# A change to a kernel

A Trainium2 kernel in raw Bass. Each change is traced through the code before it is run; then its result is given, and at the end why.

## The inputs

From the reference program:

~~~python
D_MODEL = 1024
BATCH = 1
SEQ = 512
DEPTH = 1
HEAD_DIM = 64
FOX_HEADS = 6
FOX_WIDTH = FOX_HEADS * HEAD_DIM
POOL_GROUPS = 4
POOL_GROUP_DIM = 64
POOL_WINDOWS = (2, 4, 8, 16)
POOL_WIDTH = POOL_GROUPS * POOL_GROUP_DIM
NSA_HEADS = 6
NSA_KV_HEADS = 2
NSA_REP = NSA_HEADS // NSA_KV_HEADS
NSA_WIDTH = NSA_HEADS * HEAD_DIM
KV_WIDTH = NSA_KV_HEADS * HEAD_DIM
N_BRANCH = 3
CMP_LEN = 32
CMP_STRIDE = 16
CMP_HIDDEN = 256
SEL_BLOCK = 64
SEL_TOPN = 16
WINDOW = 512
FORCE_SCORE = 1.0e4
Q_BLOCK = 128
MIX_WIDTH = FOX_WIDTH + POOL_WIDTH + NSA_WIDTH
IN_SPLITS = (FOX_WIDTH, FOX_WIDTH, FOX_WIDTH, FOX_HEADS, POOL_WIDTH, NSA_WIDTH,
             KV_WIDTH, KV_WIDTH, KV_WIDTH, KV_WIDTH, KV_WIDTH, KV_WIDTH, NSA_HEADS * N_BRANCH)
IN_WIDTH = 3 * FOX_WIDTH + FOX_HEADS + POOL_WIDTH + NSA_WIDTH + 6 * KV_WIDTH + NSA_HEADS * N_BRANCH
MEM_LEN = 256
MEM_HEADS = 4
MEM_HEAD_DIM = D_MODEL // MEM_HEADS
N_GROUPS = 4
EXPERTS_PER_GROUP = 4
FINE_TOP_K = 2
EXPERT_FF = 512
~~~

The reference program's inputs, by name, type and shape:

~~~text
x: float32 [1, 512, 1024]
mem: float32 [1, 256, 1024]
mix_norm_g: float32 [1, 1024]
w_in: float32 [1, 1024, 2584]
fox_forget_b: float32 [1, 6]
pool_w: float32 [1, 4, 64, 64]
pool_scale: float32 [1, 256]
cmp_pe_k: float32 [1, 32, 64]
cmp_pe_v: float32 [1, 32, 64]
cmp_w1_k: float32 [1, 2048, 256]
cmp_w2_k: float32 [1, 256, 64]
cmp_w1_v: float32 [1, 2048, 256]
cmp_w2_v: float32 [1, 256, 64]
nsa_gate_b: float32 [1, 18]
w_out: float32 [1, 1024, 1024]
xattn_norm_g: float32 [1, 1024]
mem_norm_g: float32 [1, 1024]
xattn_wq: float32 [1, 1024, 1024]
xattn_wk: float32 [1, 1024, 1024]
xattn_wv: float32 [1, 1024, 1024]
xattn_wo: float32 [1, 1024, 1024]
ffn_norm_g: float32 [1, 1024]
router_coarse_w: float32 [1, 1024, 4]
router_coarse_b: float32 [1, 4]
router_fine_w: float32 [1, 1024, 16]
router_fine_b: float32 [1, 16]
exp_w_gate: float32 [1, 16, 1024, 512]
exp_w_up: float32 [1, 16, 1024, 512]
exp_w_down: float32 [1, 16, 512, 1024]
final_norm_g: float32 [1024]
~~~

## The kernel

This version passes the check below. Parts that the changes do not touch are left out, as marked.

~~~python
import concourse.bass as bass
from concourse import mybir
from contextlib import ExitStack
F32 = mybir.dt.float32
F32R = mybir.dt.float32r
BF16 = mybir.dt.bfloat16
I32 = mybir.dt.int32
ALU = mybir.AluOpType
ACT = mybir.ActivationFunctionType
AX = mybir.AxisListType
P = 128
D = 1024
KD = D // P
T = 512
NT = T // P
DH = 64
FOX_H = 6
NSA_H = 6
NSA_G = 2
NSA_R = NSA_H // NSA_G
# ... lines 21 to 26 left out
CMP_LEN, CMP_STRIDE = 32, 16
N_CMP = T // CMP_STRIDE - 1
CMP_PAD = 32
# ... lines 30 to 32 left out
MEM_H = 4
NEXP = 16
# ... lines 35 to 37 left out
KF = FF // P
EPS = 1e-6
ROUT_W = NGRP + NEXP
PIECE = 2048
RAW = 3
CPART = 1024
SPLIT = 2
MRAW, MSPLIT = 6, 3
# ... lines 46 to 52 stand in the diff
    names = ["fq", "fk", "fv", "ff", "pool", "nq", "kcm", "vcm", "ksl", "vsl", "kwn", "vwn", "gate"]
    widths = [FOX_W, FOX_W, FOX_W, FOX_H, POOL_W, NSA_W] + [KV_W] * 6 + [3 * NSA_H]
    at, out = 0, {}
# ... lines 56 to 59 left out
def build(nc, A, C, out):
    O = offsets()
    with ExitStack() as ctx:
        def sb(name, shape, dt=F32):
            return ctx.enter_context(nc.sbuf_tensor(name, shape, dt))
        def sem(name):
            return ctx.enter_context(nc.semaphore(name))
# ... lines 67 to 69 left out
        whi = sb("whi", [P, SPLIT, PIECE], F32R)
        wlo = sb("wlo", [P, SPLIT, PIECE], F32R)
        with nc.sbuf_tensor("ahi", [P, KD, T], F32R) as ahi, nc.sbuf_tensor("alo", [P, KD, T], F32R) as alo:
            pass
        s2_hi = sb("s2_hi", [P, PIECE], F32R)
        s2_lo = sb("s2_lo", [P, PIECE], F32R)
# ... lines 76 to 81 stand in the diff
        gbc = sb("gbc", [P, D])
        tok = sb("tok", [P, 4, D])
        work = sb("work", [P, 2624])
# ... lines 85 to 100 left out
        stat = sb("stat", [P, 3, 20])
        zz = sb("zz", [P, 6, NT, SMALL_W])
# ... lines 103 to 109 stand in the diff
        ltok = sb("ltok", [P, NLIST], I32)
        lwt = sb("lwt", [P, NLIST])
# ... lines 112 to 120 stand in the diff
        h3d = dram("h3d", [T + P, D])
        xod = dram("xod", [T + P, D])
        def carve(at, *shape):
            n = 1
            for s in shape:
                n *= s
            ap = arena[:, at:at + n]
            if len(shape) == 1:
                return ap, at + n
            names = "abc"[:len(shape)]
            spec = f"p ({' '.join(names)}) -> p {' '.join(names)}"
# ... lines 132 to 147 stand in the diff
        X, at = carve(0, NT, D)
        QTx, at = carve(at, KD, T)
        KTm, at = carve(at, KD, MEM)
        Vm, at = carve(at, MT, D)
        assert at <= 15040
        raw_x, at = carve(NT * D, MRAW - RAW, PIECE)
        assert at <= NT * D + KD * (T + MEM)
        H3, at = carve(NT * D + KD * (T + MEM), NT, D)
        assert at <= 15040
# ... lines 157 to 165 stand in the diff
        Pr = [work[:, 512 * b:512 * b + 512] for b in range(3)] + [tok[:, b, 0:512] for b in range(2)]
        PTr = [work[:, 1536 + 512 * b:2048 + 512 * b] for b in range(2)] \
            + [tok[:, b, 512 * c:512 * c + 512] for b, c in ((0, 1), (1, 1), (2, 0), (2, 1))]
# ... lines 169 to 171 left out
        vwT = tok[:, 3, 0:T]
# ... lines 173 to 181 left out
        Ub, Sa, Sb = (work[:, UW * b:UW * (b + 1)] for b in range(3))
        pooled = work[:, 3 * UW:3 * UW + 2 * T].rearrange("p (f t) -> p f t", f=2)
# ... lines 184 to 189 stand in the diff
        memlo = mlo[:, :].rearrange("p (k t) -> p k t", k=KD)
        xghi = mhi[:, 0:KD * CHUNK].rearrange("p (k t) -> p k t", k=KD)
        xglo = mlo[:, 0:KD * CHUNK].rearrange("p (k t) -> p k t", k=KD)
# ... lines 193 to 195 left out
        at, cut = 0, []
# ... lines 197 to 200 left out
        def cols(w, c0, n):
            return w[:, c0:c0 + n].rearrange("(k p) n -> p k n", p=P)
        win, wout = A["w_in"][0], A["w_out"][0]
# ... lines 204 to 206 left out
        KEY = {}
        def piece(key, loads, grps):
            KEY[key] = len(pieces)
            for kind, idx, c0, n, eng in grps:
                groups.append((len(pieces), kind, idx, c0, n, eng))
# ... lines 212 to 231 stand in the diff
        def quarter(key, w, b, tiles, eng):
            src = w[512 * (b % 2):512 * (b % 2 + 1), 512 * (b // 2):512 * (b // 2 + 1)]
            piece(key, [(0, src.rearrange("(k p) n -> p k n", p=P))],
# ... lines 235 to 241 left out
        for b in range(4):
            two(f"xq{b}", wq, 256 * b)
        for b in range(4):
# ... lines 245 to 250 stand in the diff
        sums = 0
        for g, x in enumerate(groups):
# ... lines 253 to 283 left out
        def evacs(g, eng):
            return sum(x[5] == eng for x in groups[:g + 1])
# ... lines 286 to 345 left out
        lo_done = sem("lo_done")
        grp_done = sem("grp_done")
        evac = {"act": sem("evac_act"), "dve": sem("evac_dve")}
# ... lines 349 to 352 left out
        rows_in = sem("rows_in")
# ... lines 354 to 369 left out
        rows_zero = sem("rows_zero")
# ... lines 371 to 378 left out
        f_done = sem("f_done")
        fhi_done = sem("fhi_done")
        flo_done = sem("flo_done")
        steps = sem("pool_steps")
# ... lines 383 to 385 left out
        cw_used = sem("cw_used")
# ... lines 387 to 391 left out
        vw_tp = sem("vw_tp")
# ... lines 393 to 399 stand in the diff
        csub_done = sem("csub_done")
# ... lines 401 to 406 left out
        dch = sem("dve_chain")
# ... lines 408 to 427 left out
        yw_done = sem("yw_done")
        xg_in = sem("xg_in")
        used = sem("moe_piece_used")
# ... lines 431 to 438 left out
        y_done = sem("y_done")
        y_out = sem("y_out")
        adds_done = sem("adds_done")
        last_copied = sem("last_list_copied")
        tok_f_done = sem("tok_f_done")
        grid_done = sem("grid_done")
        last_hot_done = sem("last_hot_done")
        y_hi_done = sem("y_hi_done")
        y_lo_done = sem("y_lo_done")
        sum_mm = sem("sum_mm")
# ... lines 449 to 455 left out
        def _(sp):
# ... lines 457 to 535 left out
            pairs = sp.value_load(etab[0:1, MAXCH:MAXCH + 1], min_val=NEXP // 2 - 1, max_val=(MAXCH - 3) // 2)
            def load_turn(j, m0, loads):
                for i, (w, e) in enumerate(loads):
                    sp.wait_ge(lo_done, 6 * (j - 2) + (ND + i + 1))
# ... lines 540 to 545 left out
            with sp.Fori(1, pairs) as h:
                load_middle(2 * h, RING)
                load_middle(2 * h + 1, MRAW)
            load_middle(2 * pairs, RING)
# ... lines 550 to 555 stand in the diff
                sp.dma_start(X[:, t, :], xo_t[t]).then_inc(x_full[t], 16)
            for t in range(NT):
                sp.wait_ge(h_done, N4 + t + 1)
                sp.dma_start(out_t[t], tok[:, t, :]).then_inc(out_done[t], 16)
# ... lines 560 to 562 left out
        def _(pool):
            pool.memset(half[:, :], -0.5).then_inc(half_set, 1)
            pool.memset(spare[:, 0:1], 0.0).then_inc(half_set, 1)
            pool.memset(zeroi[:, :], 0).then_inc(half_set, 1)
# ... lines 567 to 582 left out
            pool.dma_start(bf_stage, C["bf"]).then_inc(const2_in, 16)
            pool.dma_start(pcon[:, :, :], C["pool"]).then_inc(const2_in, 16)
# ... lines 585 to 588 left out
            pool.wait_ge(pad_done, 1)
            for g in range(4):
                lo = DH * (g % 2)
                pool.dma_start(wpool[lo:lo + DH, g // 2, lo:lo + DH], A["pool_w"][0, g]).then_inc(const2_in, 16)
            pool.dma_start(tabs[:, :], C["tabs"]).then_inc(const2_in, 16)
# ... lines 594 to 607 stand in the diff
            for t in range(NT):
                pool.wait_ge(h3_out[t], 16)
            pool.wait_ge(xo_out, 16 * NT)
            pool.wait_ge(list_done, 2)
            def copy_tokens(dst, c):
                pool.tensor_tensor(dst[0:CHUNK, :], ltok[0:CHUNK, bass.ds(c, 1)], zeroi[0:CHUNK, :], ALU.add).then_inc(steps, 1)
            def copy_weights(c):
                pool.tensor_tensor(yw[0:CHUNK, :], lwt[0:CHUNK, bass.ds(c, 1)], spare[0:CHUNK, 0:1], ALU.add)\
                    .then_inc(yw_done, 1)
            def pause():
                pool.tensor_tensor(spare[:, 1:2], spare[:, 0:1], spare[:, 0:1], ALU.add).then_inc(steps, 1)
            def gather(rows_):
                pool.indirect_dma_start(tok[0:CHUNK, 0, :], None, h3d,
                                        bass.IndirectOffsetOnAxis(ap=rows_, axis=0)).then_inc(xg_in, 16)
# ... lines 622 to 632 left out
            pairs = pool.value_load(etab[0:1, MAXCH:MAXCH + 1], min_val=NEXP // 2 - 1, max_val=(MAXCH - 3) // 2)
            turns = 2 * pairs
            def add_rows(j, n):
                copy_tokens(yidx, j - 1)
                pool.wait_ge(steps, n)
                pool.wait_ge(y_done, 2 * j)
                pause()
                add()
            with pool.Fori(1, turns) as j:
# ... lines 642 to 644 left out
                pool.wait_ge(steps, 4 * j)
                pause()
                gather(xidx[0:CHUNK, :])
# ... lines 648 to 663 stand in the diff
        @block.scalar
        def _(act):
            a = nc.scalar
            chain = [0]
            def link(ins):
                chain[0] += 1
                ins.then_inc(ach, 1)
                act.wait_ge(ach, chain[0])
            act.dma_start(ident[:, :], C["ident"]).then_inc(ident_in, 16)
# ... lines 673 to 689 left out
            def square(q, src, dst=None):
                if NT <= q < N3:
                    act.wait_ge(ntp_done, 2 * (q - 1))
                a.activation(tok[:, 2 + q % 2, :] if dst is None else dst, src, ACT.Square, accum_out=stat[:, 0, q:q + 1]).then_inc(ss_done, 1)
            def norm_hi(q, dst, t):
                for b in range(2):
                    act.wait_ge(ntp_done, 2 * q + b + 1)
                    src = ps[4 + 2 * (q % 2) + b][:, :].rearrange("p (k t) -> p k t", k=4)
                    a.activation(dst[:, 4 * b:4 * b + 4, t * P:(t + 1) * P], src, ACT.Copy).then_inc(ntp_hi, 1)
            def part_hi(i):
                if i == 0:
                    act.wait_ge(h_done, NX + NT)
                act.wait_ge(cw_in, 16 * (i + 1))
                act.wait_ge(cw_used, i)
                a.activation(cw_hi[:, :], cw_raw, ACT.Copy).then_inc(cw_hi_done, 1)
# ... lines 705 to 710 stand in the diff
                    ins = a.activation(KG[kv][64:128, g, 0:T - 1], bank[64 * g:64 * g + 64, 1:T], ACT.Copy)
                return ins
            def evacuate(n):
# ... lines 714 to 723 stand in the diff
                        ins = heads_out(Kf, 2 * idx, b, 1.0)
                    elif key in ("fq1", "fk1"):
                        kv = key == "fk1"
                        if idx == 0:
# ... lines 728 to 744 stand in the diff
                        c = 512 * (int(key[2]) // 2)
                        ins = a.activation(Vm[:, idx, c:c + 512], b[:, :], ACT.Copy)
                    else:
                        assert key[:2] == "xq"
                        ins = a.activation(QTx[:, 2 * int(key[2]) + idx, :], b[:, :], ACT.Copy,
                                           scale=(D // MEM_H) ** -0.5)
                    ins.then_inc(evac["act"], 1)
# ... lines 752 to 795 left out
            a.activation(cumr[:, 0, :], ps[5][0:FOX_H, :], ACT.Copy).then_inc(cum_done, 1)
            a.activation(cumr[:, 1, :], ps[5][0:FOX_H, :], ACT.Copy, scale=-1.0).then_inc(cum_done, 1)
            for n in range(4, KEY["out0"]):
                if n > 4:
                    dense(n)
                key = ORDER[n]
                if key in ("fk0", "nq1"):
                    kv = int(key == "nq1")
                    act.wait_ge(cw_used, 4 * kv + 4)
                    act.wait_ge(bf_done, 1)
                    a.activation(gsum[:, kv, :], ps[6 + kv][64:64 + NB, 0:CMP_HID], ACT.Copy).then_inc(gpart_done, 1)
                    act.wait_ge(gsum_done, kv + 1)
# ... lines 808 to 821 stand in the diff
                        v = Pc[:, :, NSA_R * b:NSA_R * (b + 1), :]
                        a.activation(v, v, ACT.Exp).then_inc(cexp_done, 1)
            act.wait_ge(const2_in, 16 * N_CONST2)
            for f in range(2):
                act.wait_ge(mix_mm, f + 1)
                a.activation(ahi[:, 3 + f, :], ps[6 + f][:, :], ACT.Copy, scale=pscale[:, f, :]).then_inc(mix_hi, 1)
            act.wait_ge(vw_tp, 1)
            a.activation(Vw[:, :, :], ps[5][:, :].rearrange("p (t n) -> p t n", t=NT), ACT.Copy).then_inc(vwT_done, 1)
            def attention(ph):
                for k in range(ph.steps):
# ... lines 832 to 841 left out
                    if ph.has(u):
                        i, kind, h, nb = ph.units[u]
# ... lines 844 to 930 left out
            def y_out_half(b, n_used, bank=4):
                act.wait_ge(used, n_used)
                a.activation(tok[0:CHUNK, 2, 512 * b:512 * b + 512], ps[bank + b][0:CHUNK, :], ACT.Copy,
                             scale=yw[0:CHUNK, :]).then_inc(y_done, 1)
# ... lines 935 to 944 left out
            pairs = act.value_load(etab[0:1, MAXCH:MAXCH + 1], min_val=NEXP // 2 - 1, max_val=(MAXCH - 3) // 2)
            def turn(h, r, last):
                at, j = MRAW * r, 2 * h + (1 + r)
                base = RING * h + (at + 4)
# ... lines 949 to 956 left out
                if not last:
# ... lines 958 to 976 stand in the diff
        @block.vector
        def _(dve):
# ... lines 979 to 984 left out
            def link(ins):
                dve.wait_ge(dch, mark(ins))
            link(v.memset(wpool[:, :, :], 0.0))
# ... lines 988 to 994 stand in the diff
            def split(n):
                dve.wait_ge(hi_done, n + 1)
                v.tensor_tensor(wlo[:, n % SPLIT, :], raw[:, n % RAW, :], whi[:, n % SPLIT, :].bitcast(F32),
                                ALU.subtract).then_inc(lo_done, 1)
            def split_expert(m, h=None):
                n = ND + m + 1
                dve.wait_ge(hi_done, n if h is None else RING * h + n)
                hi, lo = moe_split(m)
                v.tensor_tensor(lo, moe_raw(m), hi.bitcast(F32), ALU.subtract).then_inc(lo_done, 1)
            def by_lane(ap):
                return ap.rearrange("t (q k) -> t q k", k=KD)
            def norm(q, src, dst=None):
# ... lines 1007 to 1011 left out
                v.scalar_tensor_tensor(dst, src, stat[:, 2, q:q + 1], gain, ALU.mult, ALU.mult).then_inc(h_done, 1)
            def norm_lo(q, dst, hi, t):
                for b in range(2):
# ... lines 1015 to 1017 left out
                    v.tensor_tensor(dst[sl], src, hi[sl].bitcast(F32), ALU.subtract).then_inc(ntp_lo, 1)
            def part_lo(i):
                dve.wait_ge(cw_hi_done, i + 1)
                v.tensor_tensor(cw_lo[:, :], cw_raw, cw_hi[:, :].bitcast(F32), ALU.subtract).then_inc(cw_lo_done, 1)
            def pool_tile(f, bank):
                v.tensor_copy(Ub[:, 16:UW], bank[:, :]).then_inc(evac["dve"], 1)
                dve.wait_ge(evac["dve"], f + 1)
                lo_w = POOL_WINDOWS[2 * f]
                src, dst = Ub, Sa
                width = 1
                spans = {}
                while width < POOL_WINDOWS[2 * f + 1]:
# ... lines 1030 to 1046 left out
            def compress_blocks(kv):
# ... lines 1048 to 1052 left out
                for g in range(NSA_G):
# ... lines 1054 to 1056 left out
                    for b, s in enumerate((a0, a1)):
                        pe_b = pe2[:, kv, 8 * b:8 * b + 8].unsqueeze(2).to_broadcast([P, 8, N_CMP])
                        ins = v.tensor_tensor(Fb[:, 8 * b:8 * b + 8, g, :], s, pe_b, ALU.add)
                        if (g, b) == (1, 1):
                            ins.then_inc(f_done, 1)
            def compress_lo(kv):
# ... lines 1063 to 1068 stand in the diff
                    _, kind, idx, c0, w, eng = groups[g]
                    if idx not in only:
                        continue
                    if eng != "dve":
# ... lines 1073 to 1079 stand in the diff
                        if key == "out1":
                            dve.wait_ge(x_full[idx], 32)
                        v.tensor_tensor(X[:, idx, c:c + 512], b[:, :], X[:, idx, c:c + 512], ALU.add)\
                            .then_inc(evac["dve"], 1)
# ... lines 1084 to 1134 left out
            for n in range(3, KEY["out0"]):
# ... lines 1136 to 1147 left out
                if ORDER[n] in ("fk0", "nq1"):
                    kv = int(ORDER[n] == "nq1")
                    dve.wait_ge(gpart_done, kv + 1)
# ... lines 1151 to 1156 stand in the diff
                            ins = v.tensor_copy(Vc[CMP_PAD * r:CMP_PAD * r + N_CMP, g, DH * r:DH * (r + 1)],
                                                ps[5][0:N_CMP, DH * g:DH * (g + 1)])
# ... lines 1159 to 1185 left out
            def attention(ph):
                for k in range(ph.steps):
# ... lines 1188 to 1195 left out
                    if ph.score(u):
                        i, kind, h, nb = ph.units[u]
# ... lines 1198 to 1408 left out
            pairs = dve.value_load(etab[0:1, MAXCH:MAXCH + 1], min_val=NEXP // 2 - 1, max_val=(MAXCH - 3) // 2)
# ... lines 1410 to 1424 left out
                turn(h, 1, False)
# ... lines 1426 to 1440 stand in the diff
                for b in range(2):
# ... lines 1442 to 1452 left out
        def _(pe):
            mm = nc.tensor.matmul
# ... lines 1455 to 1474 left out
            def dense(n):
# ... lines 1476 to 1480 left out
                for g in of_piece[n]:
                    _, kind, idx, c0, w, eng = groups[g]
# ... lines 1483 to 1568 left out
            for n in range(5, KEY["out0"]):
                dense(n)
                if ORDER[n] == "pool":
                    pe.wait_ge(gT_done, 1)
                    pe.wait_ge(const2_in, 16 * N_CONST2)
# ... lines 1574 to 1580 left out
                                     w2[:, 1, hb, :], start=(hb == 0), stop=(hb == 1))
                    ins.then_inc(kv2_mm, 1)
# ... lines 1583 to 1589 stand in the diff
                           maskc.rearrange("p (i c) -> p i c", i=NT).unsqueeze(2).to_broadcast([P, NT, NSA_R, CMP_PAD]),
                           start=True, stop=False)
# ... lines 1592 to 1599 stand in the diff
            pe.wait_ge(pooled_done, 2)
            for f in range(2):
                mm(ps[6 + f][:, :], wpool[:, f, :], pooled[:, f, :], start=True, stop=True).then_inc(mix_mm, 1)
            pe.wait_ge(evac["act"], evacs(of_piece[KEY["win"]][0], "act"))
# ... lines 1604 to 1606 left out
            def attention(ph):
                for k in range(ph.steps):
                    if ph.score(k):
                        i, kind, h, nb = ph.units[k]
# ... lines 1611 to 1614 left out
                        qc = slice(i * P, (i + 1) * P)
                        if kind == "x":
                            for e in range(2):
# ... lines 1618 to 1626 stand in the diff
                    if ph.has(u):
                        i, kind, h, nb = ph.units[u]
# ... lines 1629 to 1643 left out
                    if j is not None:
                        q, first, last = ph.out_of(j)
                        u = k - LAG_V
                        i, kind, h, nb = ph.units[u]
# ... lines 1648 to 1654 left out
                        if kind == "x":
                            pt = PTr[ph.sidx[u] % len(PTr)]
                            for f in range(2):
                                for b in range(nb):
                                    c0 = 2 * P * h + P * f
# ... lines 1660 to 1772 left out
            pairs = pe.value_load(etab[0:1, MAXCH:MAXCH + 1], min_val=NEXP // 2 - 1, max_val=(MAXCH - 3) // 2)
            turns = 2 * pairs
            def turn(j, last):
# ... lines 1776 to 1789 left out
                for m in range(2):
                    pe.wait_ge(lo_done, n0 + 4 + m)
# ... lines 1792 to 1796 left out
            turn(turns + 1, True)
            pe.wait_ge(he_lo, turns + 2)
# ... lines 1799 to 1814 stand in the diff
        "exp_w_gate", "exp_w_up", "exp_w_down", "final_norm_g"]
def constants():
# ... lines 1817 to 1832 left out
    qrows = np.stack([-slopes[:, None] * t[None, :], np.repeat(slopes[:, None], T, 1)]).astype(f)
    krows = np.stack([np.ones((NSA_G, T)), np.repeat(t[None], NSA_G, 0)]).astype(f)
    crows = np.stack([np.ones((NSA_G, CMP_PAD)), np.repeat(c_end[None], NSA_G, 0)]).astype(f)
# ... lines 1836 to 1841 left out
def kernel(**inputs):
# ... lines 1843 to 1850 left out
        return nc.dram_tensor(name, a.shape, mybir.dt.from_np(a.dtype), kind="ExternalInput").ap()
    A = {n: give(f"in_{n}", _np.asarray(inputs[n])) for n in _INS}
# ... lines 1853 to 1856 left out
    C = {n: give(f"c_{n}", a) for n, a in constants().items()}
# ... lines 1858 to 1861 left out
~~~

## The check

Each version is built for the chip and then run in the instruction-level simulator with its race detector on. The run must end, and the outputs must be finite and agree with the reference within bounds. A version can fail by a data race, a semaphore race, a deadlock, NaN or inf, wrong values, a read of memory that it has not written, or a refusal by the build. The simulator fills memory that was never written with NaN and refuses most reads of bytes that still belong to an earlier tile.

## Change 1, to the kernel above

~~~diff
--- before.py
+++ after.py
@@ -46,7 +46,7 @@
 RING = 2 * MRAW
 DRING = 4
 CHUNK = 96
-N_CONST, N_CONST2 = 6, 12
+N_CONST, N_CONST2, N_ROWS = 6, 12, 11
 MAXCH = NEXP + (2 * T) // CHUNK + 1
 NLIST = MAXCH + 1
 def offsets():
@@ -76,6 +76,8 @@
         raw_a = sb("raw_a", [P, 2, PIECE])
         mhi = sb("mhi", [P, KD * MEM], F32R)
         mlo = sb("mlo", [P, KD * MEM], F32R)
+        with nc.sbuf_tensor("arena_r", [P, 15040], F32R) as arena_r:
+            pass
         arena = sb("arena", [P, 15040])
         with nc.sbuf_tensor("cw_hi", [P, CPART], F32R) as cw_hi, nc.sbuf_tensor("cw_lo", [P, CPART], F32R) as cw_lo:
             pass
@@ -103,7 +105,8 @@
         nmax = sb("nmax", [P, 96])
         den = sb("den", [P, 96])
         rden = sb("rden", [P, 96])
-        coef = sb("coef", [P, 96])
+        KcA = sb("KcA", [P, NSA_G, CMP_PAD], F32R)
+        KcB = sb("KcB", [P, NSA_G, CMP_PAD], F32R)
         cst = sb("cst", [P, 5, 24])
         spare = sb("spare", [P, 2])
         zeroi = sb("zeroi", [P, 1], I32)
@@ -112,9 +115,9 @@
         xidx = sb("xidx", [P, 1], I32)
         yidx = sb("yidx", [P, 1], I32)
         yw = sb("yw", [P, 1])
-        yw_last = sb("yw_last", [P, 1])
-        tok_last = sb("tok_last", [P, 1], I32)
-        tok_f = sb("tok_f", [P, 1])
+        yw_last = sb("yw_last", [P, 2])
+        tok_last = sb("tok_last", [P, 2], I32)
+        tok_f = sb("tok_f", [P, 2])
         etab = sb("etab", [P, MAXCH + 1], I32)
         tabs = sb("tabs", [P, MAXCH + 4 + NEXP + NT + NLIST + 2 + CHUNK])
         ps = [ctx.enter_context(nc.psum_tensor(f"ps{i}", [P, 512], F32)) for i in range(8)]
@@ -132,16 +135,13 @@
             return ap.rearrange(spec, **{k: s for k, s in zip(names, shape)}), at + n
         Qf, at = carve(0, FOX_H, T)
         Kf, at = carve(at, FOX_H, T)
-        Qn, at = carve(at, NSA_H, T)
-        Ks, at = carve(at, NSA_G, T)
-        Kw, at = carve(at, NSA_G, T)
-        qk_end = at
+        fox_end = at
+        at += (NSA_H + 2 * NSA_G) * T
         Vf, at = carve(at, NT, FOX_W)
         vs_at = at
         Vs, at = carve(at, NT, KV_W)
         Vw, at = carve(at, NT, KV_W)
         Fb, _ = carve(vs_at, 16, NSA_G, N_CMP)
-        Kc, at = carve(at, NSA_G, CMP_PAD)
         Vc, at = carve(at, NSA_G, NSA_R * DH)
         Pc, at = carve(at, NT, NSA_H, CMP_PAD)
         assert at <= 15040
@@ -157,9 +157,6 @@
         first_hot = work[:, 2096:2096 + NT * CHUNK].rearrange("p (t s) -> p t s", t=NT)
         raw_r, _ = carve(0, 2, PIECE)
         raw_h, _ = carve(NT * D + KD * (T + MEM), 2, PIECE)
-        last_hot = mhi[0:CHUNK, 1152:1152 + T]
-        y_hi = [mhi[0:CHUNK, 0:512], mlo[0:CHUNK, 0:512]]
-        y_lo = [mlo[0:CHUNK, 1152:1664], mhi[0:CHUNK, 512:1024]]
         sum_bank = (2, 6, 4, 0)
         grid = tok[0:CHUNK, 3, 0:6 * CHUNK].rearrange("s (q j) -> s q j", q=6)
         KG = [tok[:, 2 + b, :].rearrange("p (g t) -> p g t", g=NSA_G) for b in range(2)]
@@ -184,6 +181,15 @@
         identb, maskb, maskc, sut, ones = (bfc[:, P * b:P * (b + 1)] for b in range(5))
         invw, corr, pscale = pcon[:, :, 0:1], pcon[:, :, 1:17], pscale_t[:, :].unsqueeze(2)
         NB = NSA_G * N_CMP
+        by_t = "p (h t) -> p h t"
+        QA = arena_r[:, fox_end:fox_end + NSA_H * T].rearrange(by_t, t=T)
+        KA = {b: arena_r[:, c:c + NSA_G * T].rearrange(by_t, t=T)
+              for b, c in (("s", fox_end + NSA_H * T), ("w", fox_end + (NSA_H + NSA_G) * T))}
+        KB = {"s": mlo[:, NSA_G * T:2 * NSA_G * T].rearrange(by_t, t=T), "w": cw_hi[:, :].rearrange(by_t, t=T)}
+        qb = [m[:, 0:n * T].rearrange(by_t, t=T) for m, n in ((mhi, 4), (mlo, 2))]
+        q_stage = tok[64:66, 0:3, :].rearrange("p a b -> p (a b)").rearrange(by_t, t=T)
+        def QB(h):
+            return qb[h // 4][:, h % 4, :]
         blk = [m[:, :].rearrange("p (j m) -> p j m", j=16) for m in (mhi, mlo)]
         gsum = work[0:NB, 512:1024].rearrange("p (k n) -> p k n", k=2)
         memhi = mhi[:, :].rearrange("p (k t) -> p k t", k=KD)
@@ -212,20 +218,22 @@
             pieces.append(loads)
         def two(key, w, c0, eng="act"):
             piece(key, [(0, cols(w, c0, 256))], [("F", f, f * P, P, eng) for f in range(2)])
-        def pair(key, w, c0, c1):
-            piece(key, [(0, cols(w, c0, P)), (P, cols(w, c1, P))], [("F", f, f * P, P, "act") for f in range(2)])
+        def pair(key, w, c0, c1, *eng):
+            piece(key, [(0, cols(w, c0, P)), (P, cols(w, c1, P))],
+                  [("F", f, f * P, P, eng[f] if eng else "act") for f in range(2)])
         piece("fv0", [(0, cols(win, O["fv"], 256))], [("T", t, 0, 256, "act") for t in range(NT)])
         pair("fq1", win, O["fq"] + 256, O["kcm"])
         pair("fk1", win, O["fk"] + 256, O["vcm"])
         two("fq0", win, O["fq"])
         two("fk0", win, O["fk"])
-        two("nq0", win, O["nq"])
-        pair("nq1", win, O["nq"] + 256, O["ksl"])
+        two("nq0", win, O["nq"], "dve")
+        pair("nq1", win, O["nq"] + 256, O["ksl"], "dve", "dve")
         two("pool", win, O["pool"], "dve")
         piece("fv1", [(0, cols(win, O["fv"] + 256, P)), (P, cols(win, O["vsl"], P))],
               [("T", t, 0, 256, "act") for t in range(NT)])
         piece("win", [(0, cols(win, O["vwn"], P)), (P, cols(win, O["kwn"], P))],
-              [("F", f, f * P, P, "act") for f in range(2)])
+              [("F", 0, 0, P, "act"), ("F", 1, P, P, "dve")])
+        HALVED = {("nq0", 0): 1, ("nq0", 1): 2, ("nq1", 0): 3, ("nq1", 1): 4, ("win", 1): 5}
         NPART = 8
         cmp_w = [A[f"cmp_w1_{c}"][0].rearrange("(i j p) n -> i p j n", j=4, p=P) for c in "kv"]
         part_after = {(key, f): 2 * m + f for m, key in enumerate(("fq0", "fk0", "nq0", "nq1")) for f in range(2)}
@@ -245,6 +253,9 @@
             quarter(f"xo{b}", wo, b, NT, "dve")
         ND = len(pieces)
         NMP = ND + 4
+        last_hot = [m[0:CHUNK, 1152:1152 + T] for m in (mhi, mlo)]
+        y_hi, y_lo = ([[w[0:CHUNK, ND % SPLIT, D * r + 512 * b:D * r + 512 * b + 512] for b in range(2)] for r in range(2)]
+                      for w in (whi, wlo))
         ORDER = sorted(KEY, key=KEY.get)
         of_piece = [[g for g, x in enumerate(groups) if x[0] == n] for n in range(ND)]
         bank_of, before_bank, last_on = [], [], {}
@@ -393,7 +404,10 @@
         gT_mm = sem("gT_mm")
         gT_done = sem("gT_done")
         kv2_mm = sem("kv2_mm")
+        kc_hi = sem("kc_hi")
         kc_done = sem("kc_done")
+        qk_hi = sem("qk_hi")
+        qb_done = sem("qb_done")
         vc_done = sem("vc_done")
         pad_done = sem("pad_done")
         cs_done = sem("cs_done")
@@ -550,6 +564,7 @@
             e, before = expert_of(2 * pairs + 1), expert_of(2 * pairs)
             load_turn(2 * pairs + 1, MRAW, ((wu, e), (wu, e), (wd, before), (wd, before), (wd, e), (wd, e)))
             sp.wait_ge(adds_done, 1)
+            sp.wait_ge(lo_done, RING * pairs + (ND + MRAW + 2))
             xo_t = xod[0:T, :].rearrange("(t p) d -> t p d", p=P)
             out_t = out[0].rearrange("(t p) d -> t p d", p=P)
             for t in range(NT):
@@ -594,14 +609,24 @@
             pool.dma_start(rbias[:, 0:NGRP], A["router_coarse_b"].to_broadcast([P, NGRP])).then_inc(const2_in, 16)
             pool.dma_start(rbias[:, NGRP:], A["router_fine_b"].to_broadcast([P, NEXP])).then_inc(const2_in, 16)
             pool.wait_ge(h_done, NT)
-            pool.memset(arena[64:P, 0:qk_end], 0.0).then_inc(rows_zero, 1)
+            pool.memset(arena[64:P, 0:fox_end], 0.0).then_inc(rows_zero, 1)
             pool.wait_ge(rows_zero, 1)
-            pool.dma_start(Qn[64:66, :, :], C["qrows"]).then_inc(rows_in, 16)
-            pool.dma_start(Ks[64:66, :, :], C["krows"]).then_inc(rows_in, 16)
-            pool.dma_start(Kw[64:66, :, :], C["krows"]).then_inc(rows_in, 16)
-            pool.dma_start(Kc[64:66, :, :], C["crows"]).then_inc(rows_in, 16)
             pool.dma_start(Qf[65:66, :, :], C["ones"]).then_inc(rows_in, 16)
             pool.dma_start(Kf[64:65, :, :], C["ones"]).then_inc(rows_in, 16)
+            for r in (64, 96):
+                pool.dma_start(KcB[r:r + 2, :, :], C["crows"]).then_inc(rows_in, 16)
+            pool.wait_ge(f_done, 2)
+            pool.wait_ge(cw_used, NPART)
+            pool.dma_start(q_stage, C["qrows"]).then_inc(rows_in, 16)
+            for m in (mhi, mlo, cw_hi):
+                pool.memset(m[64:P, :].bitcast(F32), 0.0).then_inc(rows_zero, 1)
+            pool.wait_ge(rows_zero, 4)
+            for b in range(2):
+                h0, n = 4 * b, (4, 2)[b]
+                pool.dma_start(qb[b][64:66, 0:n, :], C["qrows"][:, h0:h0 + n, :]).then_inc(rows_in, 16)
+            for b in "sw":
+                for r in (64, 96):
+                    pool.dma_start(KB[b][r:r + 2, :, :], C["krows"]).then_inc(rows_in, 16)
             for q in range(NT, N4):
                 rms(q)
             pool.wait_ge(zero_out, 32)
@@ -648,16 +673,14 @@
                 add_rows(j, 4 * j + 2)
                 pool.wait_ge(y_out, 16 * j)
                 copy_weights(j)
-            pool.tensor_tensor(yw_last[0:CHUNK, :], lwt[0:CHUNK, bass.ds(turns + 1, 1)], spare[0:CHUNK, 0:1], ALU.add)\
-                .then_inc(last_copied, 1)
-            pool.tensor_tensor(tok_last[0:CHUNK, :], ltok[0:CHUNK, bass.ds(turns + 1, 1)], zeroi[0:CHUNK, :], ALU.add)\
-                .then_inc(last_copied, 1)
+            for r in range(2):
+                pool.tensor_tensor(yw_last[0:CHUNK, r:r + 1], lwt[0:CHUNK, bass.ds(turns + r, 1)], spare[0:CHUNK, 0:1], ALU.add)\
+                    .then_inc(last_copied, 1)
+                pool.tensor_tensor(tok_last[0:CHUNK, r:r + 1], ltok[0:CHUNK, bass.ds(turns + r, 1)], zeroi[0:CHUNK, :], ALU.add)\
+                    .then_inc(last_copied, 1)
             add_rows(turns, 4 * turns)
             pool.wait_ge(y_out, 16 * turns)
-            copy_weights(turns)
-            add_rows(turns + 1, 4 * turns + 2)
-            pool.wait_ge(y_out, 16 * turns + 16)
-            pool.wait_ge(steps, 4 * turns + 3)
+            pool.wait_ge(steps, 4 * turns + 1)
             pool.tensor_tensor(spare[:, 1:2], spare[:, 0:1], spare[:, 0:1], ALU.add).then_inc(adds_done, 1)
             for q in range(N4, N4 + NT):
                 rms(q)
@@ -705,6 +728,17 @@
             def heads_out(dst, h0, bank, scale, last_inc=True):
                 a.activation(dst[0:64, h0, :], bank[0:64, :], ACT.Copy, scale=scale)
                 return a.activation(dst[0:64, h0 + 1, :], bank[64:128, :], ACT.Copy, scale=scale)
+            def halves_in(key, idx, bank):
+                for e in range(2):
+                    rows_ = slice(64 * e, 64 * e + 64)
+                    if (key, idx) in (("nq1", 1), ("win", 1)):
+                        K_ = KA["s" if key == "nq1" else "w"]
+                        a.activation(K_[0:64, e, :], bank[rows_, :], ACT.Copy)
+                        ins = a.activation(K_[64:128, e, :], bank[rows_, :], ACT.Copy)
+                    else:
+                        h = (4 if key == "nq1" else 2 * idx) + e
+                        ins = a.activation(QA[rows_, h, :], bank[rows_, :], ACT.Copy, scale=DH ** -0.5)
+                return ins
             def compress_in(kv, bank):
                 for g in range(NSA_G):
                     a.activation(KG[kv][0:64, g, :], bank[64 * g:64 * g + 64, :], ACT.Copy)
@@ -714,10 +748,16 @@
                 key = ORDER[n]
                 for g in of_piece[n]:
                     _, kind, idx, c0, w, eng = groups[g]
-                    if eng != "act":
+                    if eng != "act" and (key, idx) not in HALVED:
                         continue
                     act.wait_ge(grp_done, g + 1)
                     b = ps[bank_of[g]]
+                    if (key, idx) in HALVED:
+                        halves_in(key, idx, b).then_inc(qk_hi, 1)
+                        i = part_after.get((key, idx), NPART) + 1
+                        if i < NPART:
+                            part_hi(i)
+                        continue
                     if key == "fq0":
                         ins = heads_out(Qf, 2 * idx, b, DH ** -0.5)
                     elif key == "fk0":
@@ -728,17 +768,13 @@
                             ins = heads_out(Kf if kv else Qf, 4, b, 1.0 if kv else DH ** -0.5)
                         else:
                             ins = compress_in(int(kv), b)
-                    elif key == "nq0":
-                        ins = heads_out(Qn, 2 * idx, b, DH ** -0.5)
-                    elif key == "nq1":
-                        ins = heads_out(Qn, 4, b, DH ** -0.5) if idx == 0 else heads_out(Ks, 0, b, 1.0)
                     elif key == "fv0":
                         ins = a.activation(Vf[:, idx, 0:256], b[:, 0:256], ACT.Copy)
                     elif key == "fv1":
                         a.activation(Vf[:, idx, 256:384], b[:, 0:P], ACT.Copy)
                         ins = a.activation(Vs[:, idx, :], b[:, P:2 * P], ACT.Copy)
                     elif key == "win":
-                        ins = heads_out(Kw, 0, b, 1.0) if idx else a.activation(vwT, b[:, :], ACT.Copy)
+                        ins = a.activation(vwT, b[:, :], ACT.Copy)
                     elif key[:2] == "mk":
                         ins = a.activation(KTm[:, 2 * int(key[2]) + idx, :], b[:, 0:MEM], ACT.Copy)
                     elif key[:2] == "mv":
@@ -808,14 +844,20 @@
                     a.activation(gtok[:, kv, :], gsum[:, kv, :], ACT.Gelu_apprx_tanh)\
                         .then_inc(gelu_done, 1)
                 if key == "nq1":
+                    act.wait_ge(qk_hi, 3)
+                    for e in range(2):
+                        src = QA[64 * e:64 * e + 64, :, :].bitcast(F32)
+                        a.activation(qb[0][0:64, e:4:2, :], src[:, e:4:2, :], ACT.Copy).then_inc(qb_done, 1)
+                        a.activation(qb[1][0:64, e, :], src[:, 4 + e, :], ACT.Copy).then_inc(qb_done, 1)
                     act.wait_ge(gT_mm, 1)
                     a.activation(gT[:, :, :, :].rearrange("p a b c -> p (a b c)"), ps[6][:, 0:8 * N_CMP], ACT.Copy)\
                         .then_inc(gT_done, 1)
                 if key == "pool":
                     act.wait_ge(kv2_mm, 2)
                     act.wait_ge(pad_done, 1)
-                    a.activation(Kc[0:64, :, 0:N_CMP], ps[4][0:64, 0:2 * N_CMP].rearrange("p (g c) -> p g c", g=NSA_G),
-                                 ACT.Copy).then_inc(kc_done, 1)
+                    src = ps[4][0:64, 0:2 * N_CMP].rearrange("p (g c) -> p g c", g=NSA_G)
+                    for r in (0, 64):
+                        a.activation(KcA[r:r + 64, :, 0:N_CMP], src, ACT.Copy).then_inc(kc_hi, 1)
                 if key == "fv1":
                     for b in range(2):
                         act.wait_ge(csub_done, b + 1)
@@ -958,19 +1000,24 @@
                     split_expert(at + 12, h)
                 else:
                     he_hi_out(j + 1)
-                act.wait_ge(yw_done, j)
-                y_out_half(0, base + 6)
-                y_out_half(1, base + 6)
+                if last:
+                    act.wait_ge(last_copied, 4)
+                    act.wait_ge(used, base + 6)
+                    for b in range(2):
+                        a.activation(y_hi[0][b], ps[4 + b][0:CHUNK, :], ACT.Copy, scale=yw_last[0:CHUNK, 0:1]).then_inc(y_hi_done, 1)
+                else:
+                    act.wait_ge(yw_done, j)
+                    y_out_half(0, base + 6)
+                    y_out_half(1, base + 6)
                 if not last:
                     he_hi_out(j + 1)
             with act.Fori(0, pairs) as h:
                 turn(h, 0, False)
                 turn(h, 1, False)
             turn(pairs, 0, True)
-            act.wait_ge(last_copied, 2)
             act.wait_ge(used, RING * pairs + 12)
             for b in range(2):
-                a.activation(y_hi[b], ps[b][0:CHUNK, :], ACT.Copy, scale=yw_last[0:CHUNK, :]).then_inc(y_hi_done, 1)
+                a.activation(y_hi[1][b], ps[b][0:CHUNK, :], ACT.Copy, scale=yw_last[0:CHUNK, 1:2]).then_inc(y_hi_done, 1)
             for t in range(NT):
                 act.wait_ge(sum_done, t + 1)
                 square(N4 + t, X[:, t, :], tok[:, t, :])
@@ -988,7 +1035,8 @@
             for kv in range(2):
                 v.memset(blk[kv][:, :, NB:64].bitcast(F32), 0.0).then_inc(pad_zero, 1)
             link(v.memset(Vc[0:NSA_R * CMP_PAD, :, :], 0.0))
-            v.memset(Kc[:, :, :], 0.0).then_inc(pad_done, 1)
+            link(v.memset(KcA[:, :, :].bitcast(F32), 0.0))
+            v.memset(KcB[:, :, :].bitcast(F32), 0.0).then_inc(pad_done, 1)
             dve.wait_ge(ident_in, 16)
             for s, n in ((fold_s, SMALL_W), (fold_r, ROUT_W)):
                 v.tensor_tensor(s[:, :], ident[0:2 * n, 0:n], ident[0:2 * n, n:2 * n], ALU.add).then_inc(fold_done, 1)
@@ -1063,6 +1111,19 @@
                 dve.wait_ge(fhi_done, kv + 1)
                 v.tensor_tensor(blk[kv][:, :, 64:64 + NB], Fb.rearrange("p a b c -> p a (b c)"),
                                 blk[kv][:, :, 0:NB].bitcast(F32), ALU.subtract).then_inc(flo_done, 1)
+            def halves_lo(key, idx, bank):
+                if (key, idx) == ("nq1", 1):
+                    dve.wait_ge(cw_used, NPART)
+                for e in range(2):
+                    rows_, other = slice(64 * e, 64 * e + 64), slice(64 - 64 * e, 128 - 64 * e)
+                    if (key, idx) in (("nq1", 1), ("win", 1)):
+                        b = "s" if key == "nq1" else "w"
+                        ins = v.tensor_tensor(KB[b][0:64, e, :], bank[rows_, :], KA[b][rows_, e, :].bitcast(F32), ALU.subtract)
+                    else:
+                        h = (4 if key == "nq1" else 2 * idx) + e
+                        ins = v.scalar_tensor_tensor(QA[other, h, :], bank[rows_, :], DH ** -0.5,
+                                                     QA[rows_, h, :].bitcast(F32), ALU.mult, ALU.subtract)
+                return ins
             def evacuate(n, only=range(NT)):
                 key = ORDER[n]
                 for g in of_piece[n]:
@@ -1073,7 +1134,10 @@
                         continue
                     dve.wait_ge(grp_done, g + 1)
                     b = ps[bank_of[g]]
-                    if key == "pool":
+                    if (key, idx) in HALVED:
+                        dve.wait_ge(qk_hi, HALVED[key, idx])
+                        halves_lo(key, idx, b).then_inc(evac["dve"], 1)
+                    elif key == "pool":
                         pool_tile(idx, b)
                     else:
                         c = 512 * (int(key[-1]) // 2)
@@ -1151,6 +1215,14 @@
                     v.tensor_tensor(gsum[:, kv, :], ps[6 + kv][0:NB, 0:CMP_HID], gsum[:, kv, :], ALU.add)\
                         .then_inc(gsum_done, 1)
                 if ORDER[n] == "pool":
+                    dve.wait_ge(rows_in, 16 * N_ROWS)
+                    for b in range(2):
+                        h0, n_ = 4 * b, (4, 2)[b]
+                        v.tensor_tensor(qb[b][96:98, 0:n_, :], q_stage[:, h0:h0 + n_, :], qb[b][64:66, 0:n_, :].bitcast(F32),
+                                        ALU.subtract).then_inc(qb_done, 1)
+                    dve.wait_ge(kc_hi, 2)
+                    v.tensor_tensor(KcB[0:64, :, 0:N_CMP], ps[4][0:64, 0:2 * N_CMP].rearrange("p (g c) -> p g c", g=NSA_G),
+                                    KcA[0:64, :, 0:N_CMP].bitcast(F32), ALU.subtract).then_inc(kc_done, 1)
                     dve.wait_ge(kv2_mm, 2)
                     for g in range(NSA_G):
                         for r in range(NSA_R):
@@ -1426,15 +1498,18 @@
             turn(pairs, 0, True)
             v.tensor_tensor(grid, cgrid[0:CHUNK, 0:6].unsqueeze(2).to_broadcast([CHUNK, 6, CHUNK]),
                             siota[0:CHUNK, :].unsqueeze(1).to_broadcast([CHUNK, 6, CHUNK]), ALU.add).then_inc(grid_done, 1)
-            dve.wait_ge(last_copied, 2)
+            dve.wait_ge(last_copied, 4)
             v.tensor_copy(tok_f[0:CHUNK, :], tok_last[0:CHUNK, :]).then_inc(tok_f_done, 1)
             dve.wait_ge(grid_done, 1)
             dve.wait_ge(tok_f_done, 1)
-            v.tensor_scalar(last_hot, tok[0:CHUNK, 3, 0:T], tok_f[0:CHUNK, :], None, ALU.is_equal).then_inc(last_hot_done, 1)
-            for b in range(2):
-                dve.wait_ge(y_hi_done, b + 1)
-                v.scalar_tensor_tensor(y_lo[b], ps[b][0:CHUNK, :], yw_last[0:CHUNK, :], y_hi[b].bitcast(F32),
-                                       ALU.mult, ALU.subtract).then_inc(y_lo_done, 1)
+            for r in range(2):
+                v.tensor_scalar(last_hot[r], tok[0:CHUNK, 3, 0:T], tok_f[0:CHUNK, r:r + 1], None, ALU.is_equal)\
+                    .then_inc(last_hot_done, 1)
+            for r in range(2):
+                for b in range(2):
+                    dve.wait_ge(y_hi_done, 2 * r + b + 1)
+                    v.scalar_tensor_tensor(y_lo[r][b], ps[(4, 0)[r] + b][0:CHUNK, :], yw_last[0:CHUNK, r:r + 1],
+                                           y_hi[r][b].bitcast(F32), ALU.mult, ALU.subtract).then_inc(y_lo_done, 1)
             def add_last(t):
                 dve.wait_ge(x_full[t], 48)
                 dve.wait_ge(sum_mm, t + 1)
@@ -1583,7 +1658,8 @@
                 if ORDER[n] == "fv1":
                     pe.wait_ge(kc_done, 1)
                     pe.wait_ge(bf_done, 1)
-                    pe.wait_ge(rows_in, 16 * 6)
+                    pe.wait_ge(rows_in, 16 * N_ROWS)
+                    pe.wait_ge(qb_done, 6)
                     for b in range(2):
                         w = NSA_R * CMP_PAD
                         mm(ps[6 + b][:, 0:NT * w].rearrange("p (i r c) -> p i r c", i=NT, r=NSA_R), identb,
@@ -1592,8 +1668,10 @@
                         for r in range(NSA_R):
                             for i in range(NT):
                                 c0 = w * i + CMP_PAD * r
-                                ins = mm(ps[6 + b][:, c0:c0 + CMP_PAD], Qn[0:P, NSA_R * b + r, i * P:(i + 1) * P],
-                                         Kc[0:P, b, :], start=False, stop=(r == NSA_R - 1 and i == NT - 1))
+                                h, qc = NSA_R * b + r, slice(i * P, (i + 1) * P)
+                                mm(ps[6 + b][:, c0:c0 + CMP_PAD], QA[:, h, qc], KcA[:, b, :], start=False, stop=False)
+                                ins = mm(ps[6 + b][:, c0:c0 + CMP_PAD], QB(h)[:, qc], KcB[:, b, :], start=False,
+                                         stop=(r == NSA_R - 1 and i == NT - 1))
                         ins.then_inc(cs_done, 1)
             pe.wait_ge(vc_done, 1)
             pe.wait_ge(csub_done, 2)
@@ -1618,9 +1696,12 @@
                                 ins = mm(bank[:, 0:MEM], QTx[:, 2 * h + e, qc], KTm[:, 2 * h + e, :],
                                          start=(e == 0), stop=(e == 1))
                         else:
-                            q = (Qf if kind == "f" else Qn)[0:P, h, qc]
-                            kk = {"f": Kf, "s": Ks, "w": Kw}[kind][0:P, h if kind == "f" else h // NSA_R, 0:P * nb]
-                            mm(bank[:, 0:P * nb], q, kk, start=True, stop=False)
+                            if kind == "f":
+                                mm(bank[:, 0:P * nb], Qf[:, h, qc], Kf[:, h, 0:P * nb], start=True, stop=False)
+                            else:
+                                g = h // NSA_R
+                                mm(bank[:, 0:P * nb], QA[:, h, qc], KA[kind][:, g, 0:P * nb], start=True, stop=False)
+                                mm(bank[:, 0:P * nb], QB(h)[:, qc], KB[kind][:, g, 0:P * nb], start=False, stop=False)
                             ins = mm(bank[:, P * i:P * nb], identb, maskb, start=False, stop=True)
                         ins.then_inc(ph.scores_done, 1)
                     u = k - LAG_T
@@ -1799,16 +1880,23 @@
             for m in range(2):
                 pe.wait_ge(lo_done, 6 * turns + (NMP + 7 + m))
                 down_piece(10 + m, m, 0)
-            pe.wait_ge(last_hot_done, 1)
+            pe.wait_ge(last_hot_done, 2)
             pe.wait_ge(list_done, 2)
-            pe.wait_ge(y_done, 2 * turns + 2)
-            for t in range(NT):
+            def place_rows(t, r):
                 for b in range(2):
-                    pe.wait_ge(y_lo_done, b + 1)
+                    pe.wait_ge(y_lo_done, 2 * r + b + 1)
                     out_ = ps[sum_bank[t] + b][:, :]
-                    mm(out_, last_hot[:, t * P:(t + 1) * P], y_hi[b], start=True, stop=False)
-                    ins = mm(out_, last_hot[:, t * P:(t + 1) * P], y_lo[b], start=False, stop=True)
-                ins.then_inc(sum_mm, 1)
+                    hot = last_hot[r][:, t * P:(t + 1) * P]
+                    mm(out_, hot, y_hi[r][b], start=(r == 0), stop=False)
+                    ins = mm(out_, hot, y_lo[r][b], start=False, stop=(r == 1))
+                return ins
+            place_rows(0, 0)
+            place_rows(1, 0)
+            for t in range(2):
+                place_rows(t, 1).then_inc(sum_mm, 1)
+            for t in range(2, NT):
+                place_rows(t, 0)
+                place_rows(t, 1).then_inc(sum_mm, 1)
 _INS = ["x", "mem", "mix_norm_g", "w_in", "fox_forget_b", "pool_w", "cmp_w1_k", "cmp_w2_k", "cmp_w1_v",
         "cmp_w2_v", "nsa_gate_b", "w_out", "xattn_norm_g", "mem_norm_g", "xattn_wq", "xattn_wk", "xattn_wv",
         "xattn_wo", "ffn_norm_g", "router_coarse_w", "router_coarse_b", "router_fine_w", "router_fine_b",
~~~

### Trace

1. Hunks in order.
- `N_ROWS = 11` is added, and `arena_r` is an F32R view placed before `arena`.
- `coef` becomes `KcA`/`KcB` [128, 2, 32]. `yw_last`, `tok_last` and `tok_f` grow to 2 columns.
- The carve drops `Qn`, `Ks`, `Kw`, `Kc`; `fox_end` replaces `qk_end`. Views `QA`, `KA`, `KB`, `qb`, `q_stage` appear on `arena_r`, `mhi`, `mlo`, `cw_hi`, `tok`.
- Pieces `nq0`, `nq1` and group 1 of `win` move from eng "act" to "dve"; `HALVED` maps them to `qk_hi` values 1 to 5.
- `last_hot`, `y_hi`, `y_lo` become two-row lists; the y buffers move to `whi`/`wlo`.
- Semaphores `kc_hi`, `qk_hi`, `qb_done` are added. SP gets one extra `lo_done` wait.
- Pool gets new row DMAs and memsets, and a shorter tail (one more chunk leaves the row-add path).
- ACT gets `halves_in`, `qb` copies, `KcA` and the `y_hi` rows. DVE gets `halves_lo`, `qb` lows, `KcB` and `y_lo`. PE uses paired high/low matmuls and `place_rows`.

2. Space. `KcA` + `KcB` are 2 × 64 × 4 = 512 bytes per partition against 384 for `coef`. Three other tensors gain 4 bytes each before any padding. `arena_r` opens and closes before `arena`, the form already used for `ahi`/`alo`, and the sizes match (15040). Growth is small.

3. Row count. `rows_in` receives `Qf`, `Kf` (2), `KcB` at 64 and 96 (2), `q_stage` (1), `qb` (2), `KB` "s" and "w" at two rows each (4). That is 11, and 16 × 11 is the full sum, so the waits on `16 * N_ROWS` mean every DMA landed. `rows_zero` reaches 1 + 3 = 4, as waited.

4. Casting DMAs. `qb`, `KB` and `KcB` are F32R with fp32 DRAM sources. The Trainium skill says a float32r destination always casts and that casts need the GpSimd path; all of these are `pool.dma_start`. Legal.

5. Does Pool overwrite `mhi`/`mlo`/`cw_hi` too early? It waits for `f_done` 2 and `cw_used` 8 first. `f_done` also covers reads of `KG`, in `tok` slots 2 and 3, before `q_stage` fills slots 0 to 2. ACT writes `qb[..][0:64]` while Pool clears 64:128, which are disjoint partitions. What else lies at the address of `cw_hi` is `gbc`, whose uses are in lines left out.

6. Compression parts. `part_after` gives nq0 4, 5 and nq1 6, 7. In the `HALVED` branch `i` is 5, 6, 7, then 8, which fails `i < NPART`; for `win` it is 9. So `part_hi(5..7)` are issued once each on this branch. `part_lo` placement on DVE is left out.

7. `qk_hi` runs 1, 2 (nq0), 3, 4 (nq1), 5 (win), matching `HALVED`. DVE reads a bank only after ACT's pass over it, so those two do not collide. `halves_lo` has one PSUM and one SBUF tensor input at the same start partition, so the quadrant rule holds. `other` for e=0 is 64:128 and for e=1 is 0:64, so the low half never overwrites its own high half.

8. `qb_done`: four on ACT (two per e), two on DVE, and PE waits for 6. ACT waits for `qk_hi` 3, which covers all six heads. `kc_hi` gets 2, and DVE subtracts afterwards, then raises `kc_done`. These close.

9. Moving groups to "dve" changes the count in `evac["dve"]`. Who waits on it with a literal? `pool_tile` holds `v.tensor_copy(Ub[:, 16:UW], bank[:, :]).then_inc(evac["dve"], 1)` followed by `dve.wait_ge(evac["dve"], f + 1)`.
Before the change the "dve" groups were `pool` and the later `out`/`xo` ones. `pool` came first, so f=0 waited for 1 and f=1 for 2: exactly the copy just issued.

10. After the change the piece order is fv0, fq1, fk1, fq0, fk0, nq0, nq1, pool. The nq0 and nq1 groups raise `evac["dve"]` by `halves_lo(key, idx, b).then_inc(evac["dve"], 1)`: 1, 2, 3, 4. The copy for pool f=0 makes 5, and f=1 makes 6. The waits remain 1 and 2. No hunk touches `pool_tile`. Both waits are therefore true before the copy finishes, on every schedule.

11. Is the value needed? The next lines set `src, dst = Ub, Sa`, and the loop `while width < POOL_WINDOWS[2 * f + 1]` runs from width 1 to below 4 (f=0) or 16 (f=1). The loop body is left out, but `src` is `Ub` on its first trip, and the wait directly after the copy has no other purpose than to order that read. Could DVE's own queue order supply it? The Trainium skill says the drain between Vector instructions does not make a same-engine read-after-write safe: the tail of a tile just written was measured stale without a semaphore. The kernel's `link` helper exists for the same reason. So the first read of `Ub[:, 16:UW]` has nothing visible that orders it after the copy. This is a race on SBUF.

12. Could a wait inside the omitted loop body cover it? A later wait on `steps` counts window additions, which come after the first read. The copy increments only `evac["dve"]`, so a wait on it there would have to reach 5 or 6 to cover the copy; neither that nor an explicit drain is printed.

13. Remaining: PE's bank reuse and the ends of dense groups use `evacs(g, eng)`, which recomputes from `groups`, so those counts follow the move. Whether PE's attention waits for DVE's `KB["w"]` is in lines left out, so no finding there.

14. Tail. `last_copied` gets 2 × 2 = 4, and both consumers wait for 4. `y_hi_done` is 1, 2 for r=0 and 3, 4 for r=1, matching `2 * r + b + 1`. `place_rows(0, 0)` and `(1, 0)` write banks 2, 3 and 6, 7, while banks 4, 5 and 0, 1 still hold data. For t=2, which uses banks 4, 5, `place_rows(1, 1)` has already waited for `y_lo_done` 4. Each row sum starts at r=0 and stops at r=1. `y_hi` spans 2 × 1024 = 2048 = PIECE. SP's new wait on `lo_done` is at `RING * pairs + ND + 8`; DVE's splits do not visibly depend on that wait's successors. Pool's `adds_done` now needs `steps` 4 × turns + 1; the prologue that feeds it is left out.

15. Weighing. The stale literal in `pool_tile` is met in the projection phase, well before the tail, and is unordered on every schedule. The open items (attention on `KB["w"]`, aliases of `cw_hi`) are only possible faults. The forecast is a data race on `Ub` between the DVE copy and the first window addition.

Verdict before the run: it fails with a data race (chance of passing: 6 in 100).

### Result

The version failed with a data race.

~~~text
RaceCondition: Single-core race (core 0)
READ(work) without proper synchronization with prior op WRITE(work) which is DVE instruction #73, but this READ is only synchronized with DVE instructions through #72.
Prior Instruction I-2173 : DVE TensorCopy wait:S[grp_done]>=17 out=[dt.float32@work_set+16:[[2624, 128], [1, 512]]] in=[dt.float32@ps0_set:[[512, 128], [1, 512]]]  update:S[evac_dve]++1
Current Instruction I-2175 : DVE TensorTensor wait:S[evac_dve]>=1 out=[dt.float32@work_set+529:[[2624, 128], [1, 527]]] in=[dt.float32@work_set+1:[[2624, 128], [1, 527]], dt.float32@work_set:[[2624, 128], [1, 527]]] op=AluOpType.add  update:S[dve_chain]++1
~~~

## Trying a fix

Steps 9 to 11 found it. I-2173 is the `tensor_copy` into `Ub` (DVE instruction #73), and I-2175 reads `work` after only `S[evac_dve]>=1`, which `nq0` already met. The four moved groups that come before `pool` make this copy the fifth increment. A repair can count them, as `evacs` does.

~~~diff
--- before.py
+++ after.py
@@ -1070,5 +1070,5 @@
             def pool_tile(f, bank):
                 v.tensor_copy(Ub[:, 16:UW], bank[:, :]).then_inc(evac["dve"], 1)
-                dve.wait_ge(evac["dve"], f + 1)
+                dve.wait_ge(evac["dve"], evacs(of_piece[KEY["pool"]][f], "dve"))
                 lo_w = POOL_WINDOWS[2 * f]
                 src, dst = Ub, Sa
~~~

`evacs` gives 5 and 6 for the two pool groups, so each wait includes the copy just issued. Both increments come earlier in the DVE stream than their waits, so no deadlock is added, and no space is used. The remaining risk is a hidden fault: group 1 of `win` now ends on DVE, and the lines that order attention after `KB["w"]` and after the read of its bank are left out. The changed tail is also untested. Chance of passing: 72 in 100.

The patched version passed the check.

The pass confirms that the waits now include the pool copies, and it shows that the attention phase on `KB["w"]` and the changed tail also hold in the simulator; the patched version was not run on a chip. The patch cures the fault. The copy and the first addition were never meant to overlap, so no overlap or part of the change is given up.

## Why change 1 failed

The rule is in the code: a wait on a shared semaphore has to reach the producer's own count. The literal was right before the change because the pool groups were then the first "dve" groups. The Trainium skill's VectorE page adds that the drain does not make a same-engine read-after-write safe. It measured stale tails on trn2, so a chip may be exposed too.

The trace in hindsight. Steps 9 to 11 decided it, and they hold.

Step 12 is false in "a later wait on `steps` counts window additions": the addition in the message raises `dve_chain`, and the printed increments of `steps` are all on Pool. The step's conclusion, that no wait there covers the read, stands: the message shows the addition waiting for `S[evac_dve]>=1` and synchronized only through #72, while the copy is #73.

Step 11 leaned on a left-out loop body, whose first read the message now shows. The doubts in steps 5, 13 and 15 about `cw_hi` and `KB["w"]` are settled for the simulator by the patched version.

To carry over. When work groups move from one engine to another, recheck every literal wait on the shared completion semaphore of either engine, including waits in helpers the diff does not touch.
